# A change to a kernel

A Trainium2 kernel in Tile for eight cores. Each change is traced through the code before it is run; then its result is given, and at the end why.

## The inputs

From the reference program:

~~~python
D_MODEL = 1024
BATCH = 1
SEQ = 512
DEPTH = 2
N_HEADS = 8
Q_LORA = 256
KV_LORA = 128
QK_NOPE = 64
QK_ROPE = 32
QK_DIM = QK_NOPE + QK_ROPE
V_DIM = 64
ATTN_WIDTH = N_HEADS * V_DIM
ROPE_THETA = 10000.0
Q_BLOCK = 128
D_SSM = 512
GROUP_CH = 16
N_GROUPS = D_SSM // GROUP_CH
STATE = 64
DT_MIN = 0.001
DT_MAX = 0.1
D_FF = ((8 * D_MODEL + 3 * 256 - 1) // (3 * 256)) * 256
IN_COLS = Q_LORA + KV_LORA + QK_ROPE + D_SSM + 2 * D_MODEL
EPS = 1e-6
kernel_name = "mla_s5_gated_hybrid_encoder"
~~~

The reference program's inputs, by name, type and shape, before any split over the cores:

~~~text
x: bfloat16 [1, 512, 1024]
norm1_g: bfloat16 [2, 1024]
w_in: bfloat16 [2, 1024, 2976]
q_lat_g: bfloat16 [2, 256]
w_uq: bfloat16 [2, 256, 768]
kv_lat_g: bfloat16 [2, 128]
w_uk: bfloat16 [2, 128, 512]
w_uv: bfloat16 [2, 128, 512]
q_norm_g: bfloat16 [2, 96]
k_norm_g: bfloat16 [2, 96]
w_attn_up: bfloat16 [2, 512, 1024]
ssm_lam_re: bfloat16 [2, 2, 32, 64]
ssm_lam_im: bfloat16 [2, 2, 32, 64]
ssm_log_dt: bfloat16 [2, 2, 32]
ssm_b_re: bfloat16 [2, 2, 32, 64, 16]
ssm_b_im: bfloat16 [2, 2, 32, 64, 16]
ssm_c_re: bfloat16 [2, 2, 32, 16, 64]
ssm_c_im: bfloat16 [2, 2, 32, 16, 64]
ssm_d: bfloat16 [2, 512]
w_glu: bfloat16 [2, 512, 2048]
w_o: bfloat16 [2, 1024, 1024]
norm2_g: bfloat16 [2, 1024]
w_ffn_gate: bfloat16 [2, 1024, 2816]
w_ffn_up: bfloat16 [2, 1024, 2816]
w_ffn_down: bfloat16 [2, 2816, 1024]
~~~

## The kernel

This version passes the check below. Parts that the changes do not touch are left out, as marked.

~~~python
import math
from contextlib import ExitStack
import ml_dtypes
import numpy as np
import concourse.bass as bass
from concourse import mybir
ALU = mybir.AluOpType
AF = mybir.ActivationFunctionType
AX = mybir.AxisListType
BF = mybir.dt.bfloat16
F32 = mybir.dt.float32
FH = mybir.dt.float16
G8 = [list(range(8))]
A = ("core_a", "core_b", "hbm")
EPS = 1e-6
NL = 2
# ... lines 17 to 36 left out
def _consts():
# ... lines 38 to 54 left out
    ch = 8.0 * np.arange(64)
# ... lines 56 to 67 left out
def kernel(tc, ins, outs):
    nc = tc.nc
    V, S, T, D = nc.vector, nc.scalar, nc.tensor, nc.sync
# ... lines 71 to 82 left out
    P = InOrder()
# ... lines 84 to 89 left out
    with ExitStack() as es:
        cp = es.enter_context(tc.sbuf_pool(name="cp", bufs=1))
        wp = es.enter_context(tc.sbuf_pool(name="wp", bufs=1))
        sp = es.enter_context(tc.sbuf_pool(name="sp", bufs=1))
        wk = es.enter_context(tc.sbuf_pool(name="wk", bufs=1))
        ps = es.enter_context(tc.psum_pool(name="ps", bufs=3))
        def mm(nm):
            return ps.tile([128, 512], F32, name=nm, tag="mm", bufs=3)
        def sm(nm, shape=(128, 512), dt=F32):
            return ps.tile(list(shape), dt, name=nm, tag="sm", bufs=3)
        def bb(nm, shape=(128, 512), dt=F32):
            return ps.tile(list(shape), dt, name=nm, tag="bb", bufs=2)
# ... lines 102 to 115 left out
        xb = cp.tile([128, 512], BF, name="xb")
        for ch in range(2):
            D.dma_start(out=xb[ch * 64:ch * 64 + 64, :], in_=ins["x"][0][:, ch * 512:ch * 512 + 512])
        cf = cp.tile([128, cf_np.shape[1]], F32, name="cf")
        S.dma_start(out=cf[:], in_=cf_d[:])
        lamin = cp.tile([16, 2, 2, 64], BF, name="lamin")
        for z, nm in enumerate(("ssm_lam_re", "ssm_lam_im")):
            S.dma_start(out=lamin[:, z], in_=ins[nm][:, :, :, :].rearrange("l d g p -> (l d g) p").unsqueeze(1).to_broadcast([16, 2, 64]))
        ldt = cp.tile([128, 16], BF, name="ldt")
        P.dma_start(out=ldt[:], in_=ins["ssm_log_dt"][:, :, :].rearrange("l d g -> (l d g)").partition_broadcast(128))
        bst = wp.tile([16, 3, 1024], BF, name="bst", tag="wfd")
        for z, nm in enumerate(("ssm_b_re", "ssm_b_im", "ssm_b_re")):
# ... lines 128 to 141 left out
        qkg = cp.tile([128, NL, 2, 96], BF, name="qkg")
        ropet = cp.tile([128, 64], F32, name="ropet")
# ... lines 144 to 146 left out
        wlat, wug, wuq, wuk, wuv, wau, wgl, wo, wfu, wfd = ({} for _ in range(10))
        def wsl(l):
            return ins["w_in"][l].rearrange("(k p) c -> p k c", p=128)
        def load_lat(l, h):
            if h == 0:
                wlat[l] = wp.tile([128, 8, 416], BF, name=f"wlat{l}", tag="wlat")
            return [D.dma_start(out=wlat[l][:, h * 4:h * 4 + 4, :], in_=wsl(l)[:, h * 4:h * 4 + 4, 0:416])]
# ... lines 154 to 174 left out
        def load_o(l):
            t = wo[l] = wp.tile([128, 8, 1024], BF, name=f"wo{l}", tag="wo")
            wsrc = ins["w_o"][l].rearrange("(k p) c -> p k c", p=128)
            return [D.dma_start(out=t[:, h * 2:h * 2 + 2], in_=wsrc[:, h * 2:h * 2 + 2]) for h in range(4)]
# ... lines 179 to 191 left out
        def load_gx():
            for ch in range(2):
                D.dma_start(out=gx[ch * 64:ch * 64 + 64, :], in_=ins["norm1_g"][0:1, ch * 512:ch * 512 + 512].partition_broadcast(64))
# ... lines 195 to 197 left out
        def behind(dmas, mm_):
            for d in dmas:
                tc.add_manual_dep(d.ins, mm_.ins.name,
                                  mybir.DependencyInfo(mybir.DependencyClass.Sync, mybir.DependencyReason.DATA))
        load_gx()
        load_lat(0, 0)
        pid = D.partition_id()
        load_lat(0, 1)
# ... lines 206 to 210 left out
        for z, nm in ((0, "ssm_c_re"), (1, "ssm_c_im"), (2, "ssm_c_re")):
            D.dma_start(out=cin[:, :, z, :], in_=ins[nm][:, :, :, :, :].rearrange("l d g c p -> (g c) (l d) p"))
        D.dma_start(out=ropet[:], in_=rope_d[bass.ds(pid * 128, 128), :])
        D.dma_start(out=qkg[:, :, 0, :], in_=ins["q_norm_g"][:, :].partition_broadcast(128))
        D.dma_start(out=qkg[:, :, 1, :], in_=ins["k_norm_g"][:, :].partition_broadcast(128))
        D.dma_start(out=din[:], in_=ins["ssm_d"][:, :].rearrange("l (g c) -> (l g) c", c=16).unsqueeze(1).to_broadcast([8, 8, 16]))
        load_u(0)
        D.dma_start(out=cb[:], in_=cb_d[:])
        xr = xb
# ... lines 220 to 230 stand in the diff
        lam = cp.tile([128, 2, 16], F32, name="lam")
        dt = cp.tile([128, 16], F32, name="dt")
        are = cp.tile([128, 16], F32, name="are")
        tht = cp.tile([128, 16], F32, name="tht")
        dcol = cp.tile([128, 8], F32, name="dcol")
# ... lines 236 to 238 left out
        def tab_lam():
            plam = bb("plam", (128, 2, 16), BF)
# ... lines 241 to 253 left out
        def tab_small(l):
# ... lines 255 to 260 left out
            V.tensor_scalar(r9[:], t9[:], MAGIC, MAGIC, op0=ALU.add, op1=ALU.subtract)
# ... lines 262 to 281 left out
        def tab_rnd(l, E):
            turn, rnd = st["turn"], st["rnd"]
            E.tensor_scalar(rnd[:], turn[:], MAGIC, MAGIC, op0=ALU.add, op1=ALU.subtract)
            E.tensor_tensor(turn[:], turn[:], rnd[:], op=ALU.subtract)
        def tab_sin(l):
            turn, rnd = st["turn"], st["rnd"]
            sinR = st["sinR"] = cp.tile([128, 8, 64], FH, name=f"sinR{l}", tag="sinR")
            S.activation(rnd[:], turn[:], AF.Sin, scale=math.pi)
            S.activation(sinR[:], turn[:], AF.Sin, scale=s2pi)
            S.activation(rnd[:], rnd[:], AF.Square)
# ... lines 292 to 299 left out
        def tab_rot(l):
            cosR = st["cosR"] = cp.tile([128, 8, 64], FH, name=f"cosR{l}", tag="cosR")
            if l == 0:
                S.activation(cosR[:], st["rnd"][:], AF.Copy, scale=-2.0, bias=1.0)
            else:
                P.tensor_scalar(cosR[:], st["rnd"][:], -2.0, 1.0, op0=ALU.mult, op1=ALU.add)
# ... lines 306 to 313 left out
        def tab_b(l, E, mid=None):
# ... lines 315 to 337 left out
        def tab_bb(l):
# ... lines 339 to 349 left out
            V.tensor_tensor(bb1[:], bb1[:], tb[:], op=ALU.add)
# ... lines 351 to 353 left out
        def tab_in(z):
            if z == 0:
                st["pb"] = bb("pb", (128, 2, 16, 16), BF)
            pb = st["pb"]
            if z < 2:
                if z == 1:
                    pass
                for c in range(16):
                    T.transpose(pb[:, z, c, :], bst[:, z:z + 2, :].rearrange("a z f -> a (z f)")[:, c::16], ident[0:16, 0:16])
                return
            bxy = cp.tile([128, 2, 16, 16], BF, name="bxy")
            S.copy(bxy[:].rearrange("p z c a -> p (z c a)"), pb[:].rearrange("p z c a -> p (z c a)"))
            st["bx"], st["by"] = bxy[:, 0], bxy[:, 1]
        def tab_c0():
            pc = st["pc"] = bb("pc", (128, 2, 4, 64), BF)
            for ld in range(4):
                for z in range(2):
                    T.transpose(pc[:, z, ld, :], cin[:, ld, z:z + 2, :].rearrange(fl), ident[0:64, 0:64])
        def tab_c1(nms):
            pc = st["pc"]
            for nm, z, sc in (("c1", 0, sgn2), ("c2", 1, -1.0), ("c1s", 0, -1.0), ("c2s", 1, sgn)):
                if nm in nms:
                    t = st[nm] = cp.tile([128, 16, 16], BF, name=nm)
                    S.activation(t[:].rearrange(fl), pc[:, z].rearrange(fl), AF.Copy, scale=sc)
# ... lines 378 to 385 stand in the diff
            for g in range(4):
                if l == 0:
                    S.activation(dgc[:, g, :], ident, AF.Copy, scale=dcol[:, g:g + 1])
                else:
                    P.tensor_scalar_mul(dgc[:, l * 4 + g, :], ident, dcol[:, l * 4 + g:l * 4 + g + 1])
        def tab_wb(l, z, E, ds=range(2)):
            if z == 0 and ds[0] == 0:
                st["wb"] = cp.tile([128, 8, 8, 16], FH, name=f"wb{l}", tag="wb")
            if ds[0] == 0:
                st[f"wt{z}"] = cp.tile([128, 8, 8, 16], FH, name=f"wt{z}_{l}", tag=f"wt{z}")
            t = st[f"wt{z}"]
            pw_, bb_ = ((st["pr"], st["bb1"]), (st["pi"], st["bb2"]))[z]
            for d in ds:
                ks = slice(7, None, -1) if d == 0 else slice(8, 0, -1)
                E.tensor_tensor(t[:, d * 4:d * 4 + 4], pw_[:, d * 4:d * 4 + 4, ks].unsqueeze(3).to_broadcast(s4),
                                bb_[:, :, d * 4:d * 4 + 4].rearrange("p c a -> p a c").unsqueeze(2).to_broadcast(s4), op=ALU.mult)
        def tab_wsum(l, E):
# ... lines 403 to 418 stand in the diff
            c = st[GSP[nm][z]]
            GB[(l, nm, z)] = t
            r = []
            for ds in (slice(0, 4), slice(4, 8)) if E is P else (slice(0, 8),):
                sh = [128, ds.stop - ds.start, 9, 16]
                r.append(E.tensor_tensor(t[:, ds], (st["pr"], st["pi"])[z][:, ds].unsqueeze(3).to_broadcast(sh),
                                         c[:, l * 8 + ds.start:l * 8 + ds.stop].unsqueeze(2).to_broadcast(sh), op=ALU.mult))
            return r
        def tab_ga(l, nm, E):
            _, _, op, dst = GSP[nm]
            t = dst[l] = cp.tile(sh9, FH, name=f"g{nm}{l}", tag=f"g{nm}")
            E.tensor_tensor(t[:], st[f"g{nm}0"][:], st[f"g{nm}1"][:], op=op)
# ... lines 431 to 437 stand in the diff
                for ti in range(8):
                    bpf = bpad[:, g, (7 - ti) * 16:(7 - ti) * 16 + 128]
                    bpb = bpad[:, 4 + g, (7 - ti) * 16:(7 - ti) * 16 + 128]
                    T.matmul(pT[:, o + ti * 16:o + 128], lhsT=bpf, rhs=ga[:, g, 0:8 - ti, :].rearrange(fl), start=(ti == 0), stop=False)
                    if ti == 0:
                        T.matmul(pT[:, o:o + 128], lhsT=ident, rhs=dgc[:, l * 4 + g, :], start=False, stop=False)
                    T.matmul(pT[:, o:o + (ti + 1) * 16], lhsT=bpb, rhs=ga[:, 4 + g, 8 - ti:9, :].rearrange(fl), start=False, stop=(ti == 7))
        def tab_tg(l):
            tg = TG[l] = cp.tile([128, 4, 128], FH, name=f"tg{l}", tag="tg")
            S.copy(tg[:].rearrange(fl), st["pT"][:])
        def split(src, nm, tag, shape, eng=None):
            hi = wk.tile(shape, FH, name=f"{nm}hi", tag=f"{tag}hi")
            lo = wk.tile(shape, FH, name=f"{nm}lo", tag=f"{tag}lo")
            if eng is None:
                S.copy(hi[:], src)
# ... lines 453 to 457 left out
        def warm(n):
# ... lines 459 to 461 left out
            dm = mm(f"warm{nwarm[0]}")
            for _ in range(n):
                T.matmul(dm[:], lhsT=xb[:, 0:128], rhs=xb[:], start=True, stop=True)
        def spare(pt_, n):
            for _ in range(n):
                T.matmul(pt_[:, 256:512], lhsT=xb[:, 0:128], rhs=xb[:, 0:256], start=True, stop=True)
        def fill(w):
            w() if callable(w) else warm(w)
        def norm(xr, n, l, nm, prec, w=(0, 0)):
# ... lines 471 to 478 left out
            rs = wk.tile([128, 1], F32, name=f"rs{nm}", tag="rs")
# ... lines 480 to 488 left out
            allx = []
            def tr(z, src, h):
                hs = slice(h * 256, h * 256 + 256)
                ov = owns[z][:].rearrange("p k r -> p (k r)")
# ... lines 493 to 497 left out
            allx = [wk.tile([128, 8, 256], FH, name=f"allx{nm}{h}", tag=f"allx{h}") for h in range(2)]
            own_h = [tr(0, xh, h) for h in range(2)]
            with tc.collective(replica_groups=G8, shared_outs=[a_[:] for a_ in allx], sems=2, stream="x") as cc:
                incs = [cc.remote_dma_broadcast_einops(allx[h][:], own_h[h], remote_sem=cc.sems[h], repeat="R p f -> S p R f")
                        for h in range(2)]
                for h in range(2):
                    cc.wait_inc(cc.sems[h], incs[h], acquire=[allx[h][:]])
# ... lines 505 to 509 left out
        def bcast(out_, in_, pat, rearr=False, stream="s", own=None, **sizes):
            own = own if own is not None else out_
            with tc.collective(replica_groups=G8, shared_outs=[own], sems=1, stream=stream) as cc:
                (r,) = cc.sems
                kw = {"rearrange" if rearr else "repeat": pat}
                if sizes:
                    kw["sizes"] = sizes
                inc = cc.remote_dma_broadcast_einops(out_, in_, remote_sem=r, **kw)
                cc.wait_inc(r, inc, acquire=[own])
        class Deferred:
            def __init__(self, n, l, nm, rs, s_prev, base):
                self.n, self.l, self.nm = n, l, nm
                self.s = wk.tile([128, 1], F32, name=f"s{nm}", tag="dsc", bufs=2)
                if s_prev is None:
                    P.tensor_scalar_min(self.s[:], rs[:], 1.0)
                else:
                    P.tensor_scalar(self.s[:], rs[:], s_prev[:], 1.0, op0=ALU.mult, op1=ALU.min)
                self.es = wk.tile([128, 1], F32, name=f"es{nm}", tag="des", bufs=2)
                P.tensor_scalar(self.es[:], self.s[:], self.s[:], EPS, op0=ALU.mult, op1=ALU.mult)
                self.hs = wk.tile([128, 1], F32, name=f"hs{nm}", tag="dhs", bufs=2)
                P.tensor_scalar_mul(self.hs[:], self.s[:], 0.5)
                self.bs = base
            def base(self):
                self.x = wk.tile([128, 512], F32, name=f"xs{self.nm}", tag="xsc")
                S.activation(self.x[:], self.bs[:], AF.Copy, scale=self.s[:])
            def add(self, p0, p1, cs, src):
                V.scalar_tensor_tensor(self.x[p0:p1, cs], src, self.hs[p0:p1], self.x[p0:p1, cs], op0=ALU.mult, op1=ALU.add)
            def alloc(self):
                nm = self.nm
                self.own = wk.tile([128, 8, 64], FH, name=f"own{nm}", tag="own0")
                self.allx = [wk.tile([128, 8, 256], FH, name=f"allx{nm}{h}", tag=f"allx{h}") for h in range(2)]
            def half(self, h):
                ks = slice(h * 4, h * 4 + 4)
                pt = ps.tile([128, 4, 64], F32, name=f"pt{self.nm}{h}", tag="mm", bufs=3)
                for b in range(2):
# ... lines 545 to 558 stand in the diff
                scr = wk.tile([128, 256], BF, name=f"scr{self.nm}{h}", tag="tz")
                S.activation(scr[:], self.x[:, h * 256:h * 256 + 256], AF.Square, accum_out=self.ss[:, h:h + 1])
            def rms(self):
                nm = self.nm
                pss = sm(f"pss{nm}")
# ... lines 564 to 566 left out
                V.tensor_scalar(ms[:], pss[:, 0:1], 1.0 / 1024, self.es[:], op0=ALU.mult, op1=ALU.add)
                rs = self.rs = wk.tile([128, 1], F32, name=f"rs{nm}", tag="rs")
                P.tensor_tensor(rs[:], ms[:], mhalf[:, 0:1], op=ALU.pow)
                return m_
            def factor(self):
# ... lines 572 to 579 stand in the diff
                nm = self.nm
                self.c = wk.tile([128, 8, 64], F32, name=f"call{nm}", tag="call")
                bcast(self.c[:], self.row[:], "R p f -> S p R f", False, "c")
                self.cf = self.c[:].rearrange("p r f -> p (r f)")
            def column(self):
                self.col = wk.tile([128, 4], F32, name=f"ccol{self.nm}", tag="ccol")
                bcast(self.col[:], self.rs[0:64, :], "R (q i) f -> S (R i) (q f)", False, "cc", own=self.col[:], q=4, i=16)
        def xk(allx, kk):
            return allx[kk // 4][:].rearrange("p r (k f) -> p r k f", k=4)[:, :, kk % 4, :]
        KORD = [(b * 2 + ch, ch * 4 + b) for b in range(4) for ch in range(2)]
        W = {"n1": (6, 6), "n2": (7, 7), "lat1": 3, "wo": 9, "ffn": 12}
# ... lines 591 to 596 left out
        for l in range(NL):
            prec = l == 0
            if l == 0:
                owns, allx, low, rs1 = norm(xr, 0, l, f"a{l}", prec, (3, pre0))
            else:
                owns, allx = [nd.own], nd.allx
            pl = (mm if l else sm)(f"pl{l}")
            no = len(owns)
            def lat_mm(z, ks, first, last):
                own = owns[z]
                for i, (kx, kw) in enumerate(ks):
                    st_, sp_ = first and i == 0, last and i == len(ks) - 1
# ... lines 609 to 611 left out
            if l == 0:
# ... lines 613 to 620 left out
                nf = Deferred(1, 0, "f0", rs1, None, xr)
                nf.base()
                mlat = lat_mm(1, KL, False, True)
                tab_in(0)
                load_g2()
                load_gates(0)
            else:
# ... lines 628 to 636 stand in the diff
                for i, (kx, kw) in list(enumerate(KORD))[i0:i1]:
                    m_ = T.matmul(pu[0:64, :], lhsT=wug[l][:, kw, 0:64], rhs=xk(allx, kx), start=(i == 0), stop=(i == 7))
                return m_
            tgate, pgts = {}, {}
            def gate(z, i0=0, i1=8):
                if i0 == 0:
                    pgts[z] = (mm, sm)[z](f"pgt{l}{z}")
                for i, (kx, kw) in list(enumerate(KORD))[i0:i1]:
                    m_ = T.matmul(pgts[z][:], lhsT=wug[l][:, kw, 64 + z * 128:192 + z * 128], rhs=xk(allx, kx), start=(i == 0), stop=(i == 7))
                return m_
            def gate_t(z):
                t_ = tgate[z] = wk.tile([128, 512], FH, name=f"tg{l}{z}", tag=f"tgate{z}")
                if l == 0:
                    S.activation(t_[:], pgts[z][:], AF.Tanh, scale=0.5)
                else:
                    gs = wk.tile([128, 512], F32, name=f"gs{z}", tag="zs")
                    V.tensor_tensor(gs[:], pgts[z][:], nd.cf, op=ALU.mult)
                    S.activation(t_[:], gs[:], AF.Tanh, scale=0.5)
            def gate_u(z):
                t_ = tgate[z]
                V.tensor_scalar(t_[:], t_[:], 1.0, (1.0, 0.25)[z], op0=ALU.add, op1=ALU.mult)
            lscr = wk.tile([128, 256], BF, name=f"lscr{l}", tag="lscr")
            lss = wk.tile([128, 2], F32, name=f"lss{l}", tag="lss")
            krp = wk.tile([128, 32], F32, name=f"krp{l}", tag="krp")
            krs = wk.tile([128, 1], F32, name=f"krs{l}", tag="krs")
# ... lines 662 to 664 left out
            if l:
                rsx = wk.tile([128, 1], F32, name="rsx", tag="rsx")
                P.tensor_tensor(rsx[:], nd.rs[:], nd.rs[:], op=ALU.mult)
# ... lines 668 to 671 left out
            for rows, cols, n in ((slice(0, 64), slice(0, 256), 256), (slice(64, 128), slice(0, 128), 128)):
                if l == 0:
                    V.tensor_tensor(lat32[rows, 0:n], pl[rows, cols], glat[rows, l, 0:n], op=ALU.mult)
                else:
                    V.scalar_tensor_tensor(lat32[rows, 0:n], pl[rows, cols], nd.rs[rows], glat[rows, l, 0:n], op0=ALU.mult, op1=ALU.mult)
            for rows in (slice(0, 64), slice(64, 128)):
                V.tensor_copy(krr[rows], pl[64:128, 128:160])
# ... lines 679 to 686 stand in the diff
                else:
# ... lines 688 to 697 stand in the diff
                plt2 = ps.tile([128, 64], FH, name=f"plu{l}{z}", tag="mm", bufs=3)
                for k in range(2):
# ... lines 700 to 702 left out
                V.tensor_copy(latT[:, 2], plt2[:])
                V.tensor_copy(latT[:, 0:2], plt[:])
# ... lines 705 to 715 stand in the diff
            pv = sm(f"pv{l}")
            for hh in range(2):
# ... lines 718 to 727 left out
            qst = wk.tile([128, 8], F32, name=f"qst{l}", tag="qst")
            qrs = wk.tile([128, 8], F32, name=f"qrs{l}", tag="qrs")
# ... lines 730 to 749 stand in the diff
            V.reduce_sum(qst[:, 4:8], qscr[:, 384:640].rearrange("p (h d) -> p h d", h=4), axis=AX.X)
            V.tensor_scalar(qst[:, 4:8], qst[:, 4:8], krs[:], 1.0 / 96, op0=ALU.add, op1=ALU.mult)
            V.tensor_scalar_add(qst[:, 4:8], qst[:, 4:8], le[:, 1:2])
            P.tensor_tensor(qrs[:, 4:8], qst[:, 4:8], mhalf[:, 4:8], op=ALU.pow)
            V.reduce_sum(qst[:, 0:4], qscr[:, 0:384].rearrange("p (h d) -> p h d", h=4), axis=AX.X)
# ... lines 755 to 783 stand in the diff
                for g in range(4):
                    for tau in range(8):
                        T.matmul(pug[:, g * 64:g * 64 + 64], lhsT=eg[0:64, g, (7 - tau) * 16:(7 - tau) * 16 + 128],
                                 rhs=ut[:].rearrange("p (n t) -> p t n", t=8)[:, tau, :], start=(tau == 0), stop=(tau == 7))
# ... lines 788 to 790 left out
            V.tensor_tensor(k1[:], pk[:, 0:256].rearrange("p (h d) -> p h d", h=4),
                            qkg[:, l, 1, 0:64].unsqueeze(1).to_broadcast([128, 4, 64]), op=ALU.mult)
# ... lines 793 to 795 left out
            V.tensor_tensor(q1[:, :, 0:64], pqv[:, :, 0:64], qkg[:, l, 0, 0:64].unsqueeze(1).to_broadcast([128, 4, 64]), op=ALU.mult)
# ... lines 797 to 799 left out
            V.tensor_tensor(kf[:, :, 64:96], kr1[:].unsqueeze(1).to_broadcast([128, 4, 32]),
                            qrs[:, 4:8].unsqueeze(2).to_broadcast([128, 4, 32]), op=ALU.mult)
            kqp = {}
            def kq_split(nm):
                kqp[nm] = split(kqf[nm][:], f"{nm}f{l}", f"{nm}s", [128, 4, 96]) if prec else [kqf[nm]]
            def kq_send(nm):
                parts = kqp[nm]
                np_ = len(parts)
                ksend = wk.tile([96, 2, 4, np_, 64], FH, name=f"{nm}snd{l}", tag=f"{nm}snd")
                for y, qp in enumerate(parts):
                    pqk = sm(f"p{nm}{l}{y}", (128, 4, 2, 64), FH)
# ... lines 811 to 815 left out
                    else:
                        kqp[nm + "c"] = S.copy(dst, pqk[0:96])
                kt = wk.tile([96, np_, 8, 64], FH, name=f"{nm}t{l}", tag=f"{nm}t")
                bcast(kt[:], ksend[:].rearrange("p h j z f -> p (h j) z f"), "R p S z f -> S p z R f", True, f"{nm}t")
                return kt
            pug = ssm_shuffle()
# ... lines 822 to 836 stand in the diff
            V.tensor_tensor(q1[:, :, 64:96], q1[:, :, 64:96], qtmp[:], op=ALU.add)
# ... lines 838 to 850 stand in the diff
                    for l2 in range(NL):
# ... lines 852 to 859 stand in the diff
            for dg in range(8):
# ... lines 861 to 870 stand in the diff
            sR = st["sinR"][:].rearrange(fl)
# ... lines 872 to 877 left out
            def att_s(t):
                pS_ = pSs[t] = mm(f"pS_{l}{t}")
# ... lines 880 to 886 left out
            def att_x(t):
# ... lines 888 to 891 left out
                S.activation(pe[:], pSs[t][:], AF.Exp, bias=nmx[:], accum_out=sme[:])
# ... lines 893 to 899 left out
            def att_p(t):
                pe, _, dgs = pes[t]
                pp = sm(f"pp{l}{t}")
# ... lines 903 to 906 left out
            def att_c(t):
                pT_ = wk.tile([128, 512], FH, name=f"pT_{l}{t}", tag="pT_", bufs=2)
                S.copy(pT_[:], pes[t][3][:])
                pes[t].append(pT_)
            def att_o(t):
                po = sm(f"po{l}{t}")
# ... lines 913 to 919 left out
                if t % 2:
                    oa = wk.tile([128, 4, 256], FH, name=f"oa{l}{t // 2}", tag=f"oa{t // 2}")
# ... lines 922 to 930 stand in the diff
            V.tensor_tensor_scan(zs[:], st["dec"][:].rearrange(fl), za[:], 0.0, op0=ALU.mult, op1=ALU.add)
# ... lines 932 to 934 left out
            if l == 0:
                tab_t(0, range(4))
                tab_tg(0)
            att_s(1)
# ... lines 939 to 944 stand in the diff
                T.matmul(py[:, o:o + 64], lhsT=TG[l][:, g, :], rhs=ug[:, g, :], start=True, stop=False)
# ... lines 946 to 951 left out
            S.activation(y2[:], py[:, 0:256], AF.Square)
            att_x(1)
            V.tensor_scalar(y2[:], y2[:], 0.044715, 1.0, op0=ALU.mult, op1=ALU.add)
            V.tensor_tensor(y2[:], y2[:], py[:, 0:256], op=ALU.mult)
            att_n(0)
# ... lines 957 to 967 stand in the diff
                for g in range(4):
# ... lines 969 to 972 left out
            att_c(1)
# ... lines 974 to 978 left out
            bcast(ya[:].rearrange("p j f -> p (j f)"), yt[:], "R (i j) f -> S (R i) (j f)", False, "y", own=ya[:], j=4, i=16)
            att_o(0)
            att_n(3)
            att_o(1)
# ... lines 983 to 998 stand in the diff
            tz = wk.tile([128, 512], FH, name=f"tz{l}", tag="tz")
            b1 = wk.tile([128, 512], FH, name=f"b1{l}", tag="b1")
            c1 = wk.tile([128, 512], FH, name=f"c1_{l}", tag="xl")
            HS = [slice(0, 256), slice(256, 512)]
# ... lines 1003 to 1005 left out
            for h in range(2):
# ... lines 1007 to 1009 left out
                V.scalar_tensor_tensor(b1[:, HS[h]], tz[:, HS[h]], 1.0, c1[:, HS[h]], op0=ALU.add, op1=ALU.mult)
            for h in range(2):
                for j in range(4):
                    m_ = T.matmul(pa[h][:, HS[h]], lhsT=wau[l][:, j, :], rhs=oas[h][:, j, :], start=(j == 0), stop=(j == 3))
                if h == 0:
                    behind(t_f[8:], m_)
                V.tensor_tensor(a1[:, HS[h]], tgate[0][:, HS[h]], pa[h][:, HS[h]], op=ALU.mult)
            V.tensor_tensor(mT[:].rearrange(fl), a1[:], b1[:], op=ALU.add)
            warm(W["wo"])
# ... lines 1019 to 1047 stand in the diff
            if l + 1 < NL:
                nd = Deferred(0, l + 1, "a1", nf.rs, nf.s, x2)
            def ffn_tables():
                tab_small(l + 1)
                tab_rnd(l + 1, V)
                tab_den(l + 1)
                tab_sin(l + 1)
                tab_cos(l + 1)
                tab_b(l + 1, V)
                tab_bb(l + 1)
                nd.base()
                tab_wb(l + 1, 1, P)
# ... lines 1060 to 1065 left out
            pgu = [[(mm, bb)[f](f"pgu{l}{f}{z}") for z in range(2)] for f in range(2)]
# ... lines 1067 to 1071 left out
            for f in range(2):
                for z in range(2):
                    m_ = up(pgu[f][z], f, z, 0, 4)
# ... lines 1075 to 1080 stand in the diff
                            ffn_tables()
            tts, gcs = [], []
            def f_g(f):
# ... lines 1084 to 1086 left out
                V.tensor_tensor(gc[0:fw], pgu[f][0][0:fw], nf.cf[0:fw], op=ALU.mult)
# ... lines 1088 to 1090 left out
            def f_t(f):
                fw = FT[f]
                V.scalar_tensor_tensor(gcs[f][0:fw], tts[f][0:fw], 1.0, gcs[f][0:fw], op0=ALU.add, op1=ALU.mult)
# ... lines 1094 to 1102 left out
            pgu.append([mm(f"pgu{l}20")])
# ... lines 1104 to 1108 left out
            if l + 1 < NL:
                behind(load_qkv(l + 1) + load_u(l + 1) + load_gates(l + 1) + load_o(l + 1), mark0)
# ... lines 1111 to 1124 left out
            dsums = [sm(f"dsum{l}{h}") for h in range(2)]
            last = l + 1 == NL
            if last:
                xo = wk.tile([128, 512], BF, name="xo", tag="xo")
            else:
                xr = sp.tile([128, 512], F32, name=f"xr{l + 1}", tag="xr")
            das = {}
            def down(p):
# ... lines 1133 to 1143 left out
                for q in range(4):
                    dmm(q, (2,) if p == 0 else (0, 1, 2))
                    if q % 2 == 0 and not (q == 2 and not last and p in (1, 2)):
                        V.tensor_scalar_mul(dp[:, q], pds[q][:, 0:256], nf.col[:, q:q + 1])
                    else:
                        S.activation(dp[:, q], pds[q][:, 0:256], AF.Copy, scale=nf.col[:, q:q + 1])
                da = das[p] = wk.tile([128, 4, 256], FH, name=f"da{l}{p}", tag="da", bufs=3)
                bcast(da[:].rearrange(fl), dp[:].rearrange(fl), "R (S i) f -> S (R i) f", True, f"d{p}", own=da[:], i=16)
            def dsm(p):
                n, c0 = p // 2, (p % 2) * 256
                hn, cs = slice(n * 64, n * 64 + 64), slice(c0, c0 + 256)
                dsum = dsums[p % 2]
                for q in range(4):
                    T.matmul(dsum[hn, cs], lhsT=sel[:, q, :], rhs=das[p][:, q], start=(q == 0), stop=(q == 3))
                if not last:
                    nd.add(n * 64, n * 64 + 64, cs, dsum[hn, cs])
                else:
                    V.scalar_tensor_tensor(xo[hn, cs], dsum[hn, cs], 0.5, x2[hn, cs], op0=ALU.mult, op1=ALU.add)
            def fin(p):
                    n, c0 = p // 2, (p % 2) * 256
                    hn, cs = slice(n * 64, n * 64 + 64), slice(c0, c0 + 256)
                    xa = xaw[hn, :, p * 256:p * 256 + 256]
                    bcast(xa, xo[hn, cs], "R p f -> S p R f", False, f"fin{p}")
                    ov = out[0].rearrange("(r j) (c f) -> c j r f", r=8, c=4)
# ... lines 1168 to 1201 stand in the diff
~~~

## The check

Each version is built for the chip and then run in the instruction-level simulator with its race detector on. The run must end, and the outputs must be finite and agree with the reference within bounds. A version can fail by a data race, a semaphore race, a deadlock, NaN or inf, wrong values, a read of memory that it has not written, or a refusal by the build. The simulator fills memory that was never written with NaN and refuses most reads of bytes that still belong to an earlier tile. Tile gives a tile its slot at its first write; tiles of one tag take their slots in the order in which the code first writes them, while other ready work may be reordered; a deadlock over slots is found when the kernel is built.

## Change 1, to the kernel above

~~~diff
--- before.py
+++ after.py
@@ -220,11 +220,11 @@
         identh = cp.tile([128, 128], FH, name="identh")
         cg = cp.tile([128, NL, 2, 32], F32, name="cg")
         sgt = cp.tile([128, NL, 2, 32], F32, name="sgt")
-        def rope_tables(l):
+        def rope_tables(l, E):
             for z in range(2):
-                P.tensor_tensor(cg[:, l, z, :], ropet[:, 0:32], qkg[:, l, z, 64:96], op=ALU.mult)
-                P.tensor_tensor(sgt[:, l, z, 0:16], ropet[:, 32:48], qkg[:, l, z, 80:96], op=ALU.mult)
-                P.tensor_tensor(sgt[:, l, z, 16:32], ropet[:, 48:64], qkg[:, l, z, 64:80], op=ALU.mult)
+                E.tensor_tensor(cg[:, l, z, :], ropet[:, 0:32], qkg[:, l, z, 64:96], op=ALU.mult)
+                E.tensor_tensor(sgt[:, l, z, 0:16], ropet[:, 32:48], qkg[:, l, z, 80:96], op=ALU.mult)
+                E.tensor_tensor(sgt[:, l, z, 16:32], ropet[:, 48:64], qkg[:, l, z, 64:80], op=ALU.mult)
         st = {}
         bpad = cp.tile([128, 8, 240], FH, name="bpad")
         V.memset(bpad[:], 0.0)
@@ -378,8 +378,7 @@
         def tab_d():
             pcd = bb("pcd", (128, 8), BF)
             T.transpose(pcd[:], din[:].rearrange(fl), ident[0:8, 0:8])
-            S.copy(dcol[:], pcd[:])
-            tab_dg(0)
+            st["pcd"] = pcd
         S1, TG, GA, GB = {}, {}, {}, {}
         dgc = cp.tile([128, 8, 128], BF, name="dgc")
         def tab_dg(l):
@@ -403,16 +402,13 @@
             E.tensor_tensor(st["wb"][:], st["wt0"][:], st["wt1"][:], op=ALU.add)
         def tab_s1(l):
             wb = st["wb"]
-            s1 = S1[l] = cp.tile([128, 8, 192], FH, name=f"s1_{l}", tag="s1_")
+            s1 = S1[l] = cp.tile([128, 8, 128], FH, name=f"s1_{l}", tag="s1_")
             pS = bb(f"pS{l}", (128, 8, 128), FH)
             for dg in range(8):
                 T.transpose(pS[:, dg, :], wb[:, dg].rearrange(fl), identh[:])
             st["pS"] = pS
-            if l == 0:
-                tab_s1c(l)
         def tab_s1c(l):
-            S.copy(S1[l][:, :, 0:128], st["pS"][:])
-            S.copy(S1[l][:, :, 128:192], st["pS"][:, :, 0:64])
+            S.copy(S1[l][:], st["pS"][:])
         GSP = {"a": ("c1", "c2", ALU.add, GA), "b": ("c2s", "c1s")}
         def tab_gm(l, nm, z, E):
             t = st[f"g{nm}{z}"] = cp.tile(sh9, FH, name=f"gt{z}{nm}_{l}", tag=f"gt{z}{nm}")
@@ -431,7 +427,7 @@
         def tab_t(l, gs):
             ga = GA[l]
             if gs[0] == 0:
-                st["pT"] = bb(f"pT{l}")
+                st["pT"] = (bb if l else sm)(f"pT{l}")
             pT = st["pT"]
             for g in gs:
                 o = g * 128
@@ -545,14 +541,9 @@
                     T.transpose(pt[:, b * 2:b * 2 + 2].rearrange("p a b -> p (a b)"),
                                 self.x[:, h * 256 + b * 128:h * 256 + b * 128 + 128], identf[:])
                 V.tensor_tensor(self.own[:, ks], pt[:], gT[:, self.n, self.l, ks].unsqueeze(2).to_broadcast([128, 4, 64]), op=ALU.mult)
-            def send(self):
+            def send(self, h):
                 ov = self.own[:].rearrange("p k r -> p (k r)")
-                allx = self.allx
-                with tc.collective(replica_groups=G8, shared_outs=[a_[:] for a_ in allx], sems=2, stream="x") as cc:
-                    incs = [cc.remote_dma_broadcast_einops(allx[h][:], ov[:, h * 256:h * 256 + 256], remote_sem=cc.sems[h],
-                                                           repeat="R p f -> S p R f") for h in range(2)]
-                    for h in range(2):
-                        cc.wait_inc(cc.sems[h], incs[h], acquire=[allx[h][:]])
+                bcast(self.allx[h][:], ov[:, h * 256:h * 256 + 256], "R p f -> S p R f", False, f"x{h}")
             def square(self, h):
                 if h == 0:
                     self.ss = wk.tile([128, 2], F32, name=f"ss{self.nm}", tag="ss2")
@@ -572,8 +563,10 @@
                 nm = self.nm
                 dg = wk.tile([64, 64], F32, name=f"dg{nm}", tag="dgf")
                 V.tensor_scalar_mul(dg[:], identf[0:64, 0:64], self.rs[0:64])
-                pc_ = sm(f"pcr{nm}")
+                pc_ = self.pc = sm(f"pcr{nm}")
                 T.matmul(pc_[:, 0:64], lhsT=ones[:], rhs=dg[:], start=True, stop=True)
+            def factor_row(self):
+                nm, pc_ = self.nm, self.pc
                 self.row = wk.tile([128, 64], F32, name=f"row{nm}", tag="crow")
                 V.tensor_copy(self.row[:], pc_[:, 0:64])
             def factor_send(self):
@@ -628,9 +621,6 @@
                 nd.rms()
                 mlat = lat_mm(0, KORD, True, True)
                 nd.factor()
-                for h in range(2):
-                    hs = slice(h * 256, h * 256 + 256)
-                    V.scalar_tensor_tensor(xr[:, hs], dsums[h][:, hs], 0.5, x2[:, hs], op0=ALU.mult, op1=ALU.add)
             t_br = load_br(l)
             pu = (mm if l else bb)(f"pu{l}")
             def u_mm(i0, i1):
@@ -679,8 +669,8 @@
             lparts = split(lat32[:], f"lat{l}", "lat", [128, 256], V) if prec else [lat32]
             S.activation(lscr[64:128, 0:128], pl[64:128, 0:128], AF.Square, scale=128 ** -0.5, accum_out=lss[64:128, 1:2])
             S.activation(lscr[0:64], pl[0:64, 0:256], AF.Square, scale=1.0 / 16, accum_out=lss[0:64, 0:1])
-            V.tensor_copy(lss[0:64, 1:2], lss[64:128, 1:2])
-            V.tensor_copy(lss[64:128, 0:1], lss[0:64, 0:1])
+            P.tensor_copy(lss[0:64, 1:2], lss[64:128, 1:2])
+            P.tensor_copy(lss[64:128, 0:1], lss[0:64, 0:1])
             def lat_rs():
                 if l == 0:
                     P.tensor_scalar_add(lms[:], lss[:], EPS)
@@ -688,10 +678,11 @@
                     P.tensor_scalar(lms[:], lss[:], rsx[:], EPS, op0=ALU.mult, op1=ALU.add)
                 P.tensor_tensor(lrs[:], lms[:, 1:2].to_broadcast([128, 2]), ph[:], op=ALU.pow)
                 P.tensor_tensor(le[:], lms[:], e96[:], op=ALU.mult)
+            if l:
+                nd.factor_row()
+                nd.factor_send()
+                u_mm(0, 2)
             lat_rs()
-            if l:
-                nd.factor_send()
-                u_mm(0, 4)
             latTs = []
             for z, lp in enumerate(lparts):
                 plt = sm(f"plt{l}{z}", (128, 2, 64), FH)
@@ -705,11 +696,22 @@
                 latTs.append(latT)
             if l == 0:
                 P.tensor_scalar_mul(krp[:], krr[:], lrs[:, 0:1])
+                tab_b(0, V)
             else:
                 P.tensor_scalar(krp[:], krr[:], nd.rs[:], lrs[:, 0:1], op0=ALU.mult, op1=ALU.mult)
-            S.activation(lscr[:, 0:32], krp[:], AF.Square, accum_out=krs[:])
-            if l == 0:
-                tab_b(0, V)
+                for h in range(2):
+                    hs = slice(h * 256, h * 256 + 256)
+                    V.scalar_tensor_tensor(xr[:, hs], dsums[h][:, hs], 0.5, x2[:, hs], op0=ALU.mult, op1=ALU.add)
+                u_mm(2, 4)
+            kr1 = wk.tile([128, 32], F32, name=f"kr1{l}", tag="kr1")
+            ktmp = wk.tile([128, 32], F32, name=f"ktmp{l}", tag="ktmp")
+            def k_rope():
+                P.tensor_tensor(kr1[:], krp[:], cg[:, l, 1, :], op=ALU.mult)
+                P.tensor_tensor(ktmp[:, 0:16], krp[:, 16:32], sgt[:, l, 1, 0:16], op=ALU.mult)
+                P.tensor_tensor(ktmp[:, 16:32], krp[:, 0:16], sgt[:, l, 1, 16:32], op=ALU.mult)
+                P.tensor_tensor(kr1[:], kr1[:], ktmp[:], op=ALU.add)
+            if l:
+                k_rope()
             no = len(latTs)
             pk = sm(f"pk{l}")
             pq = sm(f"pq{l}")
@@ -730,20 +732,24 @@
             qscr = wk.tile([128, 640], F32, name=f"qscr{l}", tag="zs")
             S.activation(qscr[:, 384:640], pk[:, 0:256], AF.Square)
             S.activation(qscr[:, 0:384], pq[:, 0:384], AF.Square)
+            S.activation(lscr[:, 0:32], krp[:], AF.Square, accum_out=krs[:])
             if l:
                 u_mm(4, 8)
                 tab_s1(1)
+                gate(0, 0, 6)
+            else:
+                t_o = load_o(0)
+                behind(t_o[:2], u_mm(0, 8))
+                tab_in(1)
+                tab_c0()
+                tab_d()
                 gate(0, 0, 4)
-            else:
-                tab_c0()
-                tab_in(1)
             vs = wk.tile([64, 512], FH, name=f"vs{l}", tag="vs")
             S.activation(vs[:], pv[0:64, :], AF.Copy, scale=lrs[0:64, 1:2])
             if l:
                 tab_s1c(l)
+                tab_t(1, (2, 3))
                 tab_tg(l)
-                nf = Deferred(1, l, f"f{l}", nd.rs, nd.s, xr)
-                nf.base()
             vt = wk.tile([128, 4, 64], FH, name=f"vt{l}", tag="vt")
             bcast(vt[:].rearrange("p q f -> p (q f)"), vs[:], "R (q i) (S f) -> S (R i) (q f)", True, "v",
                   own=vt[:], q=4, i=16, f=64)
@@ -755,29 +761,27 @@
             V.tensor_scalar_add(qst[:, 0:4], qst[:, 0:4], le[:, 0:1])
             P.tensor_tensor(qrs[:, 0:4], qst[:, 0:4], mhalf[:, 0:4], op=ALU.pow)
             if l == 0:
-                rope_tables(0)
-            kr1 = wk.tile([128, 32], F32, name=f"kr1{l}", tag="kr1")
-            ktmp = wk.tile([128, 32], F32, name=f"ktmp{l}", tag="ktmp")
-            P.tensor_tensor(kr1[:], krp[:], cg[:, l, 1, :], op=ALU.mult)
-            P.tensor_tensor(ktmp[:, 0:16], krp[:, 16:32], sgt[:, l, 1, 0:16], op=ALU.mult)
-            P.tensor_tensor(ktmp[:, 16:32], krp[:, 0:16], sgt[:, l, 1, 16:32], op=ALU.mult)
-            P.tensor_tensor(kr1[:], kr1[:], ktmp[:], op=ALU.add)
+                k_rope()
             ut = wk.tile([64, 512], FH, name=f"ut{l}", tag="ut")
             if l == 0:
+                S.copy(ut[:], pu[0:64, :])
                 tab_in(2)
-                t_o = load_o(0)
-                behind(t_o[:2], u_mm(0, 8))
                 tab_c1(("c1", "c2"))
-                S.copy(ut[:], pu[0:64, :])
+                rope_tables(0, V)
+                tab_rnd(0, V)
+                tab_sin(0)
+                tab_rot(0)
                 tab_c1(("c2s", "c1s"))
-                gate(0, 0, 4)
-                tab_rnd(0, V)
+                S.copy(dcol[:], st["pcd"][:])
+                tab_dg(0)
                 tab_bb(0)
                 tab_wb(0, 1, V, (0,))
                 tab_wb(0, 1, P, (1,))
+                tab_wb(0, 0, V, (0,))
                 tab_gm(0, "a", 0, P)
             else:
                 V.tensor_tensor(ut[:], pu[0:64, :], nd.cf[0:64], op=ALU.mult)
+                nf = Deferred(1, l, f"f{l}", nd.rs, nd.s, xr)
                 tab_gm(1, "b", 0, P)
             def ssm_shuffle():
                 pug = bb(f"pug{l}")
@@ -822,15 +826,22 @@
             ug = wk.tile([128, 4, 64], FH, name=f"ug{l}", tag="ug")
             if l:
                 S.copy(ug[:].rearrange(fl), pug[:, 0:256])
+                gate(0, 6, 8)
+                gate(1, 0, 2)
             else:
-                tab_wb(0, 0, V)
+                tab_wb(0, 0, V, (1,))
             kq_split("k")
+            if l == 0:
+                tab_wsum(0, V)
             kT = kq_send("k")
             if l:
                 behind(tab_gm(1, "b", 1, P), kqp["kc"])
             else:
                 tab_gm(0, "a", 1, P)
                 S.copy(ug[:].rearrange(fl), pug[:, 0:256])
+                tab_s1(0)
+                tab_s1c(0)
+                gate(0, 4, 8)
             V.tensor_tensor(q1[:, :, 64:96], pqv[:, :, 64:96], cg[:, l, 0, :].unsqueeze(1).to_broadcast([128, 4, 32]), op=ALU.mult)
             V.tensor_tensor(qtmp[:, :, 0:16], pqv[:, :, 80:96], sgt[:, l, 0, 0:16].unsqueeze(1).to_broadcast([128, 4, 16]), op=ALU.mult)
             V.tensor_tensor(qtmp[:, :, 16:32], pqv[:, :, 64:80], sgt[:, l, 0, 16:32].unsqueeze(1).to_broadcast([128, 4, 16]), op=ALU.mult)
@@ -838,13 +849,10 @@
             V.tensor_tensor(qf[:], q1[:], qrs[:, 0:4].unsqueeze(2).to_broadcast([128, 4, 96]), op=ALU.mult)
             kq_split("q")
             if l == 0:
-                gate(0, 4, 8)
+                gate(1, 0, 4)
                 qT = kq_send("q")
-                tab_wsum(0, V)
-                tab_s1(0)
-                behind(tab_gm(0, "b", 0, P), kqp["qc"])
+                tab_gm(0, "b", 0, P)
                 tab_gm(0, "b", 1, P)
-                tab_d()
                 V.tensor_copy(identf[:], ident)
                 pg2 = sm("pg2", (128, 2, NL, 4, 2))
                 for n in range(2):
@@ -852,8 +860,6 @@
                         for b in range(4):
                             T.matmul(pg2[:, n, l2, b], lhsT=g2[:, n, l2, b * 128:b * 128 + 128], rhs=ident[0:2, 0:2], start=True, stop=True)
                 V.tensor_copy(gT[:].rearrange("p n l k -> p (n l k)"), pg2[:].rearrange("p n l b c -> p (n l b c)"))
-                tab_sin(0)
-                tab_rot(0)
                 tab_ga(0, "a", V)
             pz1 = bb(f"pz1{l}")
             pz2 = bb(f"pz2{l}")
@@ -861,10 +867,15 @@
                 o = slice(dg * 64, dg * 64 + 64)
                 ur = ug[:, dg % 4, :] if dg < 4 else ug[:, dg % 4, ::-1]
                 T.matmul(pz1[:, o], lhsT=S1[l][:, dg, 0:128], rhs=ur, start=True, stop=True)
-                mpz = T.matmul(pz2[:, o], lhsT=S1[l][:, dg, 64:192], rhs=ur, start=True, stop=True)
+                T.matmul(pz2[0:64, o], lhsT=S1[l][:, dg, 64:128], rhs=ur, start=True, stop=True)
+                mpz = T.matmul(pz2[64:128, o], lhsT=S1[l][:, dg, 0:64], rhs=ur, start=True, stop=True)
             if l:
+                gate(1, 2, 6)
                 qT = kq_send("q")
-                mpz = gate(0, 4, 8)
+                nf.base()
+                mpz = gate(1, 6, 8)
+            else:
+                gate(1, 4, 8)
             t_f = load_f(l)
             behind((t_o[2:] if l == 0 else t_br) + t_f[:8], mpz)
             cR = st["cosR"][:].rearrange(fl)
@@ -922,9 +933,9 @@
                     bcast(oa[:].rearrange("p j f -> p (j f)"), oT[:], "R (i j) f -> S (R i) (j f)", False, f"o{t // 2}",
                           own=oa[:], j=4, i=16)
                     oas.append(oa)
-            gate(1)
             if l == 0:
                 gate_t(0)
+                gate_t(1)
             V.tensor_tensor(za[:], pz1[:], cR, op=ALU.mult)
             V.tensor_tensor(zb[:], pz2[:], sR, op=ALU.mult)
             V.tensor_tensor(za[:], za[:], zb[:], op=ALU.add)
@@ -939,6 +950,8 @@
             py = bb(f"py{l}")
             pyt = bb(f"pyt{l}")
             att_x(0)
+            if l:
+                gate_t(0)
             ga = GA[l]
             for g in range(4):
                 o = g * 64
@@ -957,11 +970,13 @@
             att_s(3)
             att_p(0)
             S.activation(y2[:], y2[:], AF.Tanh, scale=math.sqrt(2 / math.pi))
+            att_c(0)
             yg = wk.tile([128, 4, 64], FH, name=f"yg{l}", tag="yg")
             V.scalar_tensor_tensor(yg[:].rearrange(fl), y2[:], 1.0, py[:, 0:256], op0=ALU.add, op1=ALU.mult)
             att_x(2)
             att_n(1)
-            att_c(0)
+            if l:
+                gate_t(1)
             spare(pyt, 3)
             pyv = pyt[0:64, :].rearrange("p (n t) -> p t n", t=8)
             for tau in range(8):
@@ -983,16 +998,11 @@
             att_c(2)
             att_p(3)
             att_c(3)
-            pa = [mm(f"pa{l}{h}") for h in range(2)]
-            for _ in range(4):
-                T.matmul(pa[0][:], lhsT=xb[:, 0:128], rhs=xb[:], start=True, stop=True)
             att_o(2)
             att_o(3)
-            if l:
-                gate_t(0)
-            gate_t(1)
             gate_u(0)
             gate_u(1)
+            pa = [mm(f"pa{l}{h}") for h in range(2)]
             pz = [bb(f"pzz{l}0"), bb(f"pzz{l}1"), sm(f"pzz{l}2")]
             a1 = wk.tile([128, 512], FH, name=f"a1{l}", tag="a1")
             mT = wk.tile([128, 8, 64], FH, name=f"mT{l}", tag="mT")
@@ -1019,29 +1029,31 @@
             mA = wk.tile([128, 8, 64], FH, name=f"mA{l}", tag="mA")
             bcast(mA[:], mT[:], "R p S f -> S p R f", True, "m")
             if l + 1 < NL:
-                rope_tables(l + 1)
+                rope_tables(l + 1, P)
                 tab_mag(l + 1)
                 tab_turn(l + 1)
                 tab_dg(l + 1)
-            pw = sm(f"pw{l}")
-            for k in range(8):
-                for ch in range(2):
-                    mpw = T.matmul(pw[ch * 64:ch * 64 + 64, :], lhsT=mA[:, k, :], rhs=wo[l][:, k, ch * 512:ch * 512 + 512],
-                             start=(k == 0), stop=(k == 7))
-                    if k == 0 and ch == 0 and l + 1 < NL:
-                        behind(load_lat(l + 1, 0) + load_lat(l + 1, 1), mpw)
+            pw = [sm(f"pw{l}{h}") for h in range(2)]
+            for h in range(2):
+                for k in range(8):
+                    for ch in range(2):
+                        mpw = T.matmul(pw[h][ch * 64:ch * 64 + 64, h * 256:h * 256 + 256], lhsT=mA[:, k, :],
+                                       rhs=wo[l][:, k, ch * 512 + h * 256:ch * 512 + h * 256 + 256], start=(k == 0), stop=(k == 7))
+                        if h == 0 and k == 0 and ch == 0 and l + 1 < NL:
+                            behind(load_lat(l + 1, 0) + load_lat(l + 1, 1), mpw)
             x2 = sp.tile([128, 512], F32, name=f"x2{l}", tag="x2")
             nf.alloc()
             for h in range(2):
                 hs = slice(h * 256, h * 256 + 256)
-                nf.add(0, 128, hs, pw[:, hs])
-            for h in range(2):
+                nf.add(0, 128, hs, pw[h][:, hs])
                 nf.half(h)
-            nf.send()
+                nf.send(h)
             allx2 = nf.allx
             for h in range(2):
                 nf.square(h)
-            V.scalar_tensor_tensor(x2[:], pw[:], 0.5, xr[:], op0=ALU.mult, op1=ALU.add)
+            for h in range(2):
+                hs = slice(h * 256, h * 256 + 256)
+                V.scalar_tensor_tensor(x2[:, hs], pw[h][:, hs], 0.5, xr[:, hs], op0=ALU.mult, op1=ALU.add)
             warm(4)
             nf.rms()
             warm(4)
@@ -1075,6 +1087,7 @@
                     if f == 0 and z == 0:
                         mark0 = m_
                         nf.factor()
+                        nf.factor_row()
                         nf.factor_send()
                         nf.column()
                         if l + 1 < NL:
@@ -1168,34 +1181,33 @@
                     (D if p % 2 == 0 else S).dma_start(out=ov[p], in_=xa)
             if last:
                 xaw = wp.tile([128, 8, 1024], BF, name="xaw", tag="wo")
-            down(0)
-            if not last:
+            if last:
+                down(0)
+                down(1)
+                down(2)
+                dsm(0)
+                down(3)
+                fin(0)
+                for p in range(1, 4):
+                    dsm(p)
+                    fin(p)
+            else:
+                down(0)
                 tab_wb(l + 1, 0, V, (1,))
-            down(1)
-            if not last:
+                down(2)
                 tab_wsum(l + 1, V)
-            down(2)
-            if not last:
+                down(1)
                 tab_ga(l + 1, "a", V)
-            dsm(0)
-            down(3)
-            if last:
-                fin(0)
-                dsm(1)
-                fin(1)
+                dsm(0)
+                down(3)
+                nd.alloc()
                 dsm(2)
-                fin(2)
-                dsm(3)
-                fin(3)
-            else:
+                nd.half(0)
+                nd.send(0)
+                nd.square(0)
                 dsm(1)
                 tab_t(1, (0, 1))
-                dsm(2)
-                nd.alloc()
                 dsm(3)
-                nd.half(0)
-                nd.square(0)
                 nd.half(1)
-                nd.send()
+                nd.send(1)
                 nd.square(1)
-                tab_t(1, (2, 3))
~~~

### Trace

1. The hunks, in order.
   - `rope_tables(l, E)`: its engine becomes an argument. It writes `cg` and `sgt`.
   - `tab_d`: keeps `pcd` in `st`, so the copy to `dcol` and `tab_dg(0)` move out.
   - `tab_s1`/`tab_s1c`: `s1` goes from [128,8,192] to [128,8,128], with one copy.
   - `tab_t`: `pT` of layer 0 moves from tag bb to sm.
   - `Deferred.send(h)`: one broadcast per half, on streams `x0` and `x1`.
   - `factor` is split, giving a new `factor_row`. The `xr` update of layer 1 moves later.
   - Two `lss` copies move from V to P.
   - `u_mm` is cut into 0-2, 2-4 and 4-8 in layer 1. `k_rope` becomes a function. The square of `krp` moves.
   - Layer 0 reorders `load_o`, `u_mm`, `tab_in(1)`, `tab_c0`, `tab_d` and the gates. `tab_t(1, (2, 3))` moves into layer 1.
   - The `ut` block is reordered, and `rope_tables(0, V)` sits inside it.
   - Gates are interleaved around `kq_send`. `pz2` is written by two 64-column matmuls.
   - `gate_t`, `att_c(0)` and `pa` move, and the dummy matmuls on `pa` go.
   - `pw` becomes two sm tiles, and the sends are per half.
   - The tail of layer 0 uses the order `down` 0, 2, 1, 3.

2. `rope_tables` and the new `k_rope`: who writes `cg` and `sgt` before they are read? Both are allocated with `cg = cp.tile([128, NL, 2, 32], F32, name="cg")` and its `sgt` twin in a pool with bufs=1. In the printed code the only writes are the three `E.tensor_tensor` lines inside `rope_tables`. The calls after the change are `rope_tables(0, V)` in the layer-0 `ut` block and `rope_tables(l + 1, P)` after the `mA` broadcast. The signature now needs two arguments, so an unchanged hidden call with one argument could not run.

3. Layer 0, in code order around this place. After `P.tensor_tensor(qrs[:, 0:4], ...)` comes `if l == 0:` followed by `k_rope()`. Its first line is `P.tensor_tensor(kr1[:], krp[:], cg[:, l, 1, :], op=ALU.mult)` with l = 0, so it reads `cg[:, 0, 1, 0:32]`. The next two lines read `sgt[:, 0, 1, 0:16]` and `sgt[:, 0, 1, 16:32]`. Only afterwards come `S.copy(ut[:], ...)`, `tab_in(2)`, `tab_c1(("c1", "c2"))` and `rope_tables(0, V)`. In the old code `rope_tables(0)` stood directly before the `kr1` lines, and the diff deletes that call there.

4. Could scheduling put the V writes first? Dependencies are taken from traced order. A read traced before a write becomes a write-after-read edge, so V's write must wait for P's read. No order of ready work reverses that. Even on separate queues the edge points the wrong way. At the read, `cg` has had no first write and so holds no slot with data. In layer 0, `k_rope` therefore reads bytes that nothing has written. Could a left-out line fill `cg`? No printed line does, and the earlier code needed none.

5. Layer 1 of the same function: `if l: k_rope()` reads `cg[:, 1, 1]`, written by `rope_tables(1, P)` during layer 0, well before. `krp` is written by P just above. That part is sound.

6. `pcd` and the bb slots in layer 0, bufs=2. First writes in order, from `pb` to `pS0`: `pb`, `pu0`, `pc`, `pcd`, `pug0`, `pS0`. `pc` and `pcd` need `pu0` and `pb` released. `S.copy(ut[:], ...)` and the `bxy` copy in `tab_in(2)` release them, and these need only `u_mm(0, 8)` and `tab_in(1)`, both ahead of `tab_c0` on TensorE. `pug0` then needs `pc` or `pcd`, read by `tab_c1` and the `dcol` copy on S. S waits before that for `tab_rnd(0, V)`, which needs no matmul of `pug0`. No cycle.

7. `s1` at 128 columns: the old operand `S1[:, dg, 64:192]` was columns 64..127 followed by 0..63. The new pair writes `pz2[0:64]` from 64:128 and `pz2[64:128]` from 0:64, the same rows. Each has `start=True`; the Trainium skill's PSUM page says the bits are cleared only in the quadrants written, so the second leaves quadrants 0 and 1 alone.

8. sm slots in layer 1, bufs=3. `dsum00` and `dsum01` stay held until the moved `xr` lines. `pss` and then `pcr` take the third slot. Can `plt` get one? `factor_row` copies `pcr` on V, and stands before the `plt` transposes, so the slot comes free. After `latT` the `xr` lines free the `dsum` pair, ahead of `pk`, `pq` and `pv`. Later `pgt11` keeps one slot until `gate_t(1)`, with two left for `pqk` and `pp`. This place closes.

9. mm in layer 1: `pl1`, `pu1` and `plu10` fill three slots. `pgt10` waits for `pl1`, whose readers all precede it. `pS_` 0 and 1 then sit beside `pgt10`, and `gate_t(0)` follows `att_x(0)`. `gs0` and `gs1` share tag zs, where the Tanh of `gs0` precedes the write of `gs1`. Whether the scan's `zs` uses that tag is in left-out lines.

10. `nd` at the tail: `half(0)` needs columns 0:256 of both row halves, which are `dsm(0)` and `dsm(2)`; both precede it. `da` with bufs=3: the fourth first write is `down(3)`, after `dsm(0)` frees a slot. `pw`: `nf.add` takes `pw[h][:, hs]`, written by eight accumulating steps per half. Two `pw` tiles plus `pss` make three sm slots. `send(h)` reads only the `own` half that `half(h)` wrote.

11. The `lss` copies on P touch SBUF only, which GpSimd may access. `tab_wb(0, 0, V, (0,))` creates `wb` and `wt0` before the call with `(1,)`, and `tab_wsum` follows both.

12. Weighing: the slot, bank and stream changes close on the printed lines. Steps 2 to 4 do not. In layer 0 `k_rope()` is traced before the only lines that write `cg[:, 0]` and `sgt[:, 0]`, on every schedule. The forecast is a read of never-written memory at the first `kr1` multiply.

Verdict before the run: it reads memory that it has not written, or goes out of bounds (chance of passing: 3 in 100).

### Result

The version read memory that it had not written, or went out of bounds.

~~~text
concourse.bass_interp.WorkerFailure: Worker process crashed during simulation: 3 (exit code 1), 6 (exit code 1), 7 (exit code 1)
Worker 3 raised RuntimeError: Attempt to read data for sbuf tensor cg_175 (id: 33) accessed memory that's uninitialized
(The other workers' errors are in this exception's `raised`, and on stderr.)
~~~

## Trying a fix

Step 3 found this fault. Worker 3's uninitialized `cg_175` is `cg`: layer 0's `k_rope()` reads it before `rope_tables(0, V)` writes it. The printed exception names workers 3, 6 and 7, but carries only worker 3's message. The tables must be traced before that call.

~~~diff
--- before.py
+++ after.py
@@ -762,4 +762,5 @@
             P.tensor_tensor(qrs[:, 0:4], qst[:, 0:4], mhalf[:, 0:4], op=ALU.pow)
             if l == 0:
+                rope_tables(0, V)
                 k_rope()
             ut = wk.tile([64, 512], FH, name=f"ut{l}", tag="ut")
@@ -768,5 +769,4 @@
                 tab_in(2)
                 tab_c1(("c1", "c2"))
-                rope_tables(0, V)
                 tab_rnd(0, V)
                 tab_sin(0)
~~~

With `rope_tables(0, V)` ahead of `k_rope()`, all reads of `cg[:, 0]` and `sgt[:, 0]` follow their writes. The lines it passes, `S.copy(ut[:], ...)`, `tab_in(2)` and `tab_c1`, issue no V work, so V keeps its order. No tile or space is added. P now waits for V's six products, which need only loaded inputs. The remaining risk is a second fault in the reordered sends or slots that the early crash hid. Chance of passing: 83 in 100.

The patched version passed the check.

The run confirms that writing layer 0's tables before `k_rope()` clears the fault and that no second one stood behind it in the simulator; it was not run on a chip. The patch cures the fault and gives up only the later place of the call; the tables stay on V, and P waits for V's products. No test ran `send(h)`, the slot moves or any other hunk alone, so none is proven by itself.

## Why change 1 failed

The deciding rule is the one in step 4: dependencies follow traced order, so a read does not wait for a write traced after it, and that later write waits for the read. In the first kernel `rope_tables(0)`, on P, stood just before the `kr1` reads and protected them.

By the code, the failing version has the fault on a chip too: the `kr1` and `ktmp` multiplies would take whatever bytes lay in `cg` and `sgt`, and layer 0's rotated keys would be right only by accident. That was not run.

The trace in hindsight. Steps 2 to 4 decided it.

Step 8, "with two left for `pqk` and `pp`": for the k transposes one is left, as the last `pqv` reads come after `kq_send("k")`; that `pqv` views `pq` rests on left-out lines.

Step 9, "`pgt10` waits for `pl1`": `plu10`, freed by `V.tensor_copy(latT[:, 2], plt2[:])`, could serve it as well. Step 9 also left the tag of the scan's `zs` to unseen lines.

Step 12, "the slot, bank and stream changes close": no step tested the streams `x0` and `x1`; step 10 checked only the source half. Nor did any step test the move of layer 0's `pT` to tag sm, which step 1 lists; step 6 covers bb only and step 8 covers layer 1 only.

The patched version's pass settles these doubts for the simulator.

To carry over. When reads, or the calls that write what they read, are moved, find for each table the calls that write the slice that is read, and check that they are still traced before the reads.
